# A change to a kernel

A Trainium2 kernel in raw Bass. Each change is traced through the code before it is run; then its result is given, and at the end why.

## The inputs

From the reference program:

~~~python
D_MODEL = 1024
BATCH = 1
SEQ = 256
DEPTH = 1
CHUNK = 64
PLE_DIM = 256
EPS = 1e-6
D_SGU = 1024
SGU_BLOCK = 128
SGU_HEADS = 8
SGU_HEAD_DIM = D_SGU // SGU_HEADS
D_CONV = 1024
CONV_WIDTH = 31
D_POOL = 1024
POOL_WINDOWS = (2, 4, 8, 16)
POOL_GROUPS = len(POOL_WINDOWS)
POOL_GROUP_DIM = D_POOL // POOL_GROUPS
N_BRANCH = 3
D_IN = 2 * D_SGU + 2 * D_CONV + D_POOL + N_BRANCH * D_MODEL
SPLITS = (2 * D_SGU, 2 * D_SGU + 2 * D_CONV, 2 * D_SGU + 2 * D_CONV + D_POOL)
D_FF = -(-8 * D_MODEL // (3 * 256)) * 256
HEAD_DIM = 64
N_HEADS_DIL = 8
N_HEADS_SB = 8
D_DIL = N_HEADS_DIL * HEAD_DIM
D_SB = N_HEADS_SB * HEAD_DIM
D_MIX = D_DIL + D_SB
DILATION_PATTERNS = ((128, 1), (512, 4), (2048, 16))
SB_BLOCK = 128
N_GROUPS = 4
EXPERTS_PER_GROUP = 8
N_EXPERTS = N_GROUPS * EXPERTS_PER_GROUP
TOP_K = 2
D_FF_EXPERT = D_MODEL // 2
MOE_BLOCK = 128
NORM_EPS = 1e-6
_drawn_inputs = setup_inputs
def setup_inputs(seed=0):
    out = dict(first_inputs(seed))
    for name, value in second_inputs(seed + 1).items():
        if name != "x":
            out[name + "_2"] = value
    return out
def setup_inputs(seed=0):
    import zlib
    import numpy as np
    out = dict(_drawn_inputs(seed))
    spreads = {}
    factors = {'g_sgu_v': 3.193,
     'b_sgu_v': 8.0,
     'b_dw': 3.369,
     'b_conv_ln': 6.66,
     'b_ada_2': 3.798,
     'g_mix_2': 8.0,
     'g_dil_out_2': 8.0,
     'g_sb_out_2': 8.0,
     'g_ffn_2': 8.0,
     'g_final_2': 2.873}
    for name, (base, spread) in spreads.items():
        noise = np.random.default_rng([zlib.crc32(name.encode()), seed]).standard_normal(out[name].shape)
        drawn = base * np.exp(spread * noise) if base else spread * noise
        out[name] = __import__('jax').numpy.asarray(drawn.astype(out[name].dtype))
    for name, factor in factors.items():
        out[name] = (out[name] * factor).astype(out[name].dtype)
    return out
~~~

## The kernel

This version passes the check below. Parts that the changes do not touch are left out, as marked.

~~~python
from contextlib import ExitStack
import numpy as np
import concourse.bass as bass
from concourse import mybir
F32 = mybir.dt.float32
F32R = mybir.dt.float32r
I32 = mybir.dt.int32
ALU = mybir.AluOpType
ACTF = mybir.ActivationFunctionType
AX = mybir.AxisListType.X
T = 256
D = 1024
# ... lines 13 to 16 left out
NRAW = 4
NSP = 3
CAP = 32
BIG = 1e30
def constants():
    p = np.arange(128)
    at, parts, n = {}, [], 0
# ... lines 24 to 26 left out
        at[name] = (n, a.shape[1])
# ... lines 28 to 51 left out
    def wait_ge(self, sem, value):
        if value > self.seen.get(id(sem), 0):
            self.eng.wait_ge(sem, value)
            self.seen[id(sem)] = value
    def up(self, sem):
        n = self.count[id(sem)] = self.count.get(id(sem), 0) + 1
        self.latest = sem, n
        return sem
# ... lines 60 to 63 left out
        self.pieces, self.half = pieces, half
def by_columns(r, h):
    return k8(r)[:, :, 128 * h:128 * h + 128]
def by_rows(r, h):
    return r[:, 1024 * h:1024 * h + 1024]
def k8(t):
    return t.rearrange("p (k n) -> p k n", k=8)
def k2(t):
    return t.rearrange("p (k n) -> p k n", k=2)
def k4(t):
    return t.rearrange("p (k n) -> p k n", k=4)
def cols(w, a, n):
    return w[:, a:a + n].rearrange("(k p) n -> p k n", p=128)
def stream_plan(I):
    units, first = [], {}
    def plan(stage, pieces, half=by_columns):
        first.setdefault(stage, len(units))
        units.append(Unit(pieces, half))
    def whole(stage, w, a, half=by_columns):
        plan(stage, [(k8, cols(w, a, 256))], half)
    w_in, w_ff, w_ada, w2 = I["w_in"][0], I["w_ffn_in"][0], I["w_ada_2"][0], I["w_in_2"][0]
# ... lines 85 to 99 left out
    for n in range(4):
        whole("pool_out", I["w_pool_out"][0], 256 * n)
    for n in range(4):
# ... lines 103 to 112 stand in the diff
        whole("ff", w_ff, 256 * n)
        whole("ff", w_ff, 2816 + 256 * n)
        for _ in range(2 if n % 4 == 2 else 1):
            ada_unit()
    for c in range(11):
        if c:
            ada_unit()
# ... lines 120 to 126 stand in the diff
                           ("ks1", 2304, by_columns), ("vs0", 2560, by_rows), ("vs1", 2816, by_rows),
                           ("qd0", 0, by_columns), ("kd0", 512, by_columns), ("qd1", 256, by_columns),
                           ("kd1", 768, by_columns), ("vd0", 1024, by_rows), ("vd1", 1280, by_rows)):
# ... lines 130 to 134 left out
        u.slot = v % NRAW
        u.landed = 16 * sum(len(units[i].pieces) for i in range(u.slot, v + 1, NRAW))
# ... lines 137 to 150 left out
def program(nc, I, out, const_at):
    with ExitStack() as ctx:
        def sem(name):
            return ctx.enter_context(nc.semaphore(name))
        ps = [ctx.enter_context(nc.psum_tensor(f"ps{i}", [128, 512], F32)) for i in range(8)]
        base = (nc.sbuf_base + 31) // 32 * 32
        def at(name, off, n, dt=F32, parts=128):
            assert base + 4 * (off + n) <= nc.sbuf_usable_end, (name, off, n)
            return nc.alloc_sbuf_tensor_at(name, [parts, n], dt, offset=base + 4 * off)[:, :]
        O_X, O_RAW, O_SPL, O_XA, O_XB, O_AR = 3456, 5504, 13696, 25984, 30080, 34176
# ... lines 161 to 166 left out
        ident, ones, mean, iota = c_("ident"), c_("ones"), c_("mean"), c_("iota")
        before, upto = c_("before"), c_("upto")
        X = at("X", O_X, 2048).rearrange("p (t n) -> p t n", t=2)
        COL = at("COL", 2056, 336)
        SM = at("SM", 2392, 640)
        RAW = [at(f"raw{i}", O_RAW + 2048 * i, 2048) for i in range(NRAW)]
        SPH = [at(f"sph{i}", O_SPL + 4096 * i, 2048, F32R) for i in range(NSP)]
        SPLO = [at(f"spl{i}", O_SPL + 4096 * i + 2048, 2048, F32R) for i in range(NSP)]
        XA = tuple(k8(at(n, O_XA + 2048 * i, 2048, F32R)) for i, n in enumerate(("xah", "xal")))
        XB = tuple(k8(at(n, O_XB + 2048 * i, 2048, F32R)) for i, n in enumerate(("xbh", "xbl")))
# ... lines 177 to 182 left out
        def ar(off, n, k=None):
            ar_n[0] += 1
            v = at(f"ar{ar_n[0]}", O_AR + off, n)
            return v if k is None else v.rearrange("p (k n) -> p k n", k=k)
        units, first, ada_at, ff_at, wide_at = stream_plan(I)
# ... lines 188 to 195 left out
        TMP = ar(16880, 1024)
        ZB = ar(6144, 8 * 272, 8)
        WS, WST = ar(0, 1024), ar(1024, 1024)
        BSR, TAB = ar(2048, 1024), ar(3072, 1024)
        SQ = ar(10480, 2048, 8)
        ADA = ar(0, 6144)
# ... lines 202 to 213 stand in the diff
        QK = {kind: ar(6144 + 1024 * n, 1024, 4) for n, kind in enumerate(("qd", "kd", "qs", "ks"))}
        VV = {kind: ar(10240 + 1024 * n, 1024, 2) for n, kind in enumerate(("vd", "vs"))}
        TMPA = at("tmpa", O_XA, 1024)
# ... lines 217 to 260 left out
        cond = small(8)
# ... lines 262 to 272 left out
        raw_sem = [sem(f"d_raw{i}") for i in range(NRAW)]
        slot_sem = [sem(f"d_slot{i}") for i in range(NS)]
        d_x0, d_x1, d_idn, d_cst, d_rows, d_vecs = (sem(n) for n in (
            "d_x0", "d_x1", "d_idn", "d_cst", "d_rows", "d_vecs"))
        d_ws, d_gmp, d_ada, d_gfp, d_p, d_wr, d_gf2, d_gfi, d_out = (sem(n) for n in (
# ... lines 278 to 284 stand in the diff
        x_ok = sem("x_ok")
        X1, X2, X3, X4 = 0, 12, 24, 40
        (n_mm, col_mm, tile0_mm, ws_mm, wsum_mm, mix_mm, mean_mm, pool_mm, wide_mm, xt_mm, mc_mm, mr_mm, sb_mm,
         sbs_mm, sv_mm, di_mm, dt_mm, dv_mm, o_mm, rt_mm, rk_mm, ov_mm, xg_mm, gu_mm, turn_mm,
         down_mm, y_mm) = (
            sem(n) for n in (
# ... lines 291 to 301 stand in the diff
        (blank_ok, dg_ok, col_ok, vst_ok, vn_ok, glu_ok, tap_ok, wst_ok, tab_ok, mix_ok, pools_ok, cc_ok, cn_ok,
         bra_ok, brc_ok, brb_ok, az_ok, ada_ok, ffm_ok, mc_ok, hf_ok, sbm_ok, sbw_ok, os_ok, dim_ok,
# ... lines 304 to 311 left out
        bank_of, taken = {}, {}
        tm_units = [first[s] + n for s, m in (("v", 4), ("w_out", 4), ("ple_gate", 4), ("vs0", 1), ("vs1", 1),
                                              ("vd0", 1), ("vd1", 1), ("w_out_2", 4)) for n in range(m)]
# ... lines 315 to 321 stand in the diff
            return min(2 * n + 3, NFF)
        def head(kind, h):
# ... lines 324 to 330 left out
        def tensor(e):
            w = Seq(e)
            free = [[] for _ in range(8)]
            turn_at, held = [0], set()
            def bank(name):
                i = turn_at[0]
                while i in held:
                    i = (i + 1) % 8
                turn_at[0] = (i + 1) % 8
                bank_of[name] = i
                return i
            def claim(b):
                for s, n in free[b]:
                    w.wait_ge(s, n)
# ... lines 345 to 367 left out
            def product(o, sh, sl, mh, ml, start, stop):
                e.matmul(o, sh, mh, start=start, stop=False)
                e.matmul(o, sh, ml, start=False, stop=False)
                return e.matmul(o, sl, mh, start=False, stop=stop)
            def landed(part, each):
                return lambda k: (act_lo, part_at[part] + each * (k // 2) + each)
            def fm_unit(v, name, xT, ready):
                u = units[v]
                H, L = k8(SPH[u.n % NSP]), k8(SPLO[u.n % NSP])
                b = bank(name)
                claim(b)
                for h in range(2):
                    c = slice(h * 128, h * 128 + 128)
                    w.wait_ge(lo_ok, 2 * u.n + h + 1)
                    for k in range(8):
                        if ready:
                            w.wait_ge(*ready(k))
                        mm = product(ps[b][:, h * 256:h * 256 + 256], H[:, k, c], L[:, k, c], xT[0][:, k, :],
# ... lines 386 to 409 stand in the diff
                return bb
            def token_major(stage, xT, ready):
                bb = [bank((stage, j)) for j in range(4)]
# ... lines 413 to 419 stand in the diff
                H, L = k2(SPH[u.n % NSP]), k2(SPLO[u.n % NSP])
                for k in range(2):
                    w.wait_ge(lo_ok, 2 * u.n + k + 1)
                    for j in range(4):
                        cc, cn = slice((j // 2) * 128, (j // 2) * 128 + 128), slice((j % 2) * 512, (j % 2) * 512 + 512)
                        claim(bb[j])
                        mm = product(ps[bb[j]][:, :], xT[0][:, k, cc], xT[1][:, k, cc], H[:, k, cn], L[:, k, cn],
                                     start and k == 0, stop and k == 1)
                        if stop and k == 1 and j < 3:
                            mm.then_inc(w.up(wide_mm), 1)
                    mm.then_inc(w.up(half_used), 1)
# ... lines 431 to 468 left out
            def mix(i):
# ... lines 470 to 491 left out
            for n in range(12):
# ... lines 493 to 499 left out
                elif n == 10:
                    w.wait_ge(sq_ok, 1)
# ... lines 502 to 508 left out
            w.wait_ge(raw_sem[u.slot], u.landed)
            w.wait_ge(pools_ok, 17)
# ... lines 511 to 519 left out
            for n in range(4):
                b = fm_unit(first["pool_out"] + n, ("brc", n), XA, landed("pool", 2))
                free[b] = [(brc_ok, 2 * n + 2)]
# ... lines 523 to 534 stand in the diff
            for n in range(NFF // 2):
                b = fm_unit(ff_at[n], ("fg", n), XB, landed("norm2", 2))
                free[b] = [(ffa_ok, lead(n))]
                b = fm_unit(ff_at[n] + 1, ("fu", n), XB, None)
# ... lines 539 to 553 stand in the diff
                for j in range(4):
# ... lines 555 to 565 stand in the diff
                for k in range(8):
                    o = (k % 2) * 256 + tt * 128
                    claim(bb[k // 2])
                    mm = e.transpose(ps[bb[k // 2]][:, o:o + 128], X[:, tt, k * 128:k * 128 + 128], ident)
            mm.then_inc(w.up(xt_mm), 1)
# ... lines 571 to 588 stand in the diff
            x_att = landed("norm3", 1)
            def qk(kind):
                b = fm_unit(first[kind], kind, XB, x_att)
                free[b] = [(qkv_ok, qkv_at[kind])]
# ... lines 593 to 605 stand in the diff
                for h in range(4 * g, 4 * g + 4):
                    b = bank(("sb", h))
                    claim(b)
# ... lines 609 to 681 left out
            vv("vd0")
# ... lines 683 to 693 stand in the diff
                claim(b)
# ... lines 695 to 700 left out
                free[b] = [(act_lo, part_at["heads"] + 2 * n + 2)]
# ... lines 702 to 708 stand in the diff
                for k in range(8):
                    o = (k % 2) * 256 + tt * 128
                    claim(bb[k // 2])
                    mm = e.transpose(ps[bb[k // 2]][:, o:o + 128], H2[:, tt, k * 128:k * 128 + 128], ident)
            mm.then_inc(w.up(xt_mm), 1)
# ... lines 714 to 823 left out
        def scalar(e):
# ... lines 825 to 838 left out
            def take(v):
                while begun[0] < next_split(v):
                    split_one()
            def own():
                w.wait_ge(*w.latest)
# ... lines 844 to 853 left out
            def high(bank_name, dst, k0, scale):
                b = bank_of[bank_name]
                for k in range(k0, k0 + 2):
                    v = ps[b][:, (k - k0) * 256:(k - k0) * 256 + 256]
                    if scale:
                        e.activation(dst[0][:, k, :], v, ACTF.Copy, scale=scale(k)).then_inc(w.up(act_hi), 1)
                    else:
                        e.activation(dst[0][:, k, :], v, ACTF.Copy).then_inc(w.up(act_hi), 1)
# ... lines 862 to 933 left out
            for n in range(12):
                v = first["g"] + n
                take(v)
                w.wait_ge(half_used, 2 * units[v].n + 2)
                e.activation(G[:, 2 * n:2 * n + 2, :], k2(ps[bank_of["g", n]]), ACTF.Sigmoid).then_inc(w.up(g_ok), 1)
                if n == 8:
                    w.wait_ge(cc_ok, 1)
                    w.wait_ge(mix_ok, 12)
                    e.activation(SQ, CVO, ACTF.Square).then_inc(w.up(sq_ok), 1)
            w.wait_ge(mean_mm, 2)
            own()
            e.activation(ps[bank_of["var"]][:, 256:512], ps[bank_of["var"]][:, 0:256], ACTF.Sqrt, bias=c_("eps"))\
                .then_inc(w.up(crs_ok), 1)
            def silu(c0):
                w.wait_ge(cn_ok, 2)
                for c in (c0, c0 + 1):
                    e.activation(CVO[:, c, :], CVO[:, c, :], ACTF.Silu, bias=col("b_conv_ln", c),
                                 scale=col("g_conv_ln", c)).then_inc(w.up(silu_ok), 1)
# ... lines 952 to 956 left out
            take(first["pool"])
# ... lines 958 to 963 stand in the diff
            w.wait_ge(silu_ok, 8)
            for n in range(4):
                e.activation(XB[0][:, 2 * n:2 * n + 2, :], CVO[:, 2 * n:2 * n + 2, :], ACTF.Copy)\
                    .then_inc(w.up(act_hi), 1)
            for n in range(4):
                take(first["conv_out"] + n)
                w.wait_ge(half_used, 2 * units[first["pool_out"] + 3].n + 2)
                w.wait_ge(brb_ok, 2 * n + 2)
                e.activation(XA[0][:, 2 * n:2 * n + 2, :], k2(ps[bank_of["brb", n]]), ACTF.Copy)\
# ... lines 973 to 986 stand in the diff
                                     accum_out=ss4[p][:, j:j + 1]).then_inc(w.up(post_ok), 1)
                    w.wait_ge(x_ok, X0 + 6 * tt + 1)
                    root(ssp[p][:, tt:tt + 1], 1.0 / D).then_inc(w.up(post_ok), 1)
# ... lines 990 to 996 stand in the diff
                e.activation(TMP[:, 0:1024], X[:, tt, :], ACTF.Square, accum_out=ss2[:, tt:tt + 1])\
                    .then_inc(w.up(nsq_ok), 1)
                root(ss2[:, tt:tt + 1], 1.0 / D).then_inc(w.up(nsq_ok), 1)
            w.wait_ge(n_mm, 4)
# ... lines 1001 to 1006 stand in the diff
                e.activation(FF[0][:, 2 * n:2 * n + 2, :], k2(ps[bank_of["fu", n]]), ACTF.Copy).then_inc(w.up(ffa_ok), 1)
            for n in range(NFF // 2):
# ... lines 1009 to 1011 left out
                w.wait_ge(half_used, 2 * units[v].n + 2)
                if n >= 2:
                    w.wait_ge(ffm_ok, lead(n - 2))
                e.activation(TMPF[:, h:h + 512], ps[bank_of["fg", n]][:, :], ACTF.Silu).then_inc(w.up(ffa_ok), 1)
                if n:
                    ff_high(n - 1)
# ... lines 1018 to 1051 stand in the diff
            warm(ACTF.Sqrt)
            w.wait_ge(x_ok, X3 + 16)
# ... lines 1054 to 1058 left out
            def qk(kind):
                v, n = first[kind], int(kind[2])
                take(v)
                w.wait_ge(half_used, 2 * units[v].n + 2)
                e.activation(QK[kind[:2]][:, 2 * n:2 * n + 2, :], k2(ps[bank_of[kind]]), ACTF.Copy)\
                    .then_inc(w.up(qkv_ok), 1)
            def vv(kind):
                v, n = first[kind], int(kind[2])
                take(v)
                for tt in range(2):
                    if tt:
                        w.wait_ge(half_used, 2 * units[v].n + 2)
                    else:
# ... lines 1072 to 1082 stand in the diff
                for h in range(4):
                    w.wait_ge(sb_mm, 4 * g + h + 1)
# ... lines 1085 to 1100 left out
            def di_turn(g):
                for h in range(4):
# ... lines 1103 to 1108 stand in the diff
            vv("vs0")
            sb_scores(1)
# ... lines 1111 to 1117 left out
            di_soft(0)
            vv("vd0")
# ... lines 1120 to 1126 stand in the diff
            for n, O in enumerate((OD, OS)):
                for tt in range(2):
                    own()
# ... lines 1130 to 1137 stand in the diff
            for n in range(4):
                w.wait_ge(o_mm, n + 1)
# ... lines 1140 to 1146 stand in the diff
                e.activation(TMPX, X[:, tt, :], ACTF.Square, accum_out=sh[:, tt:tt + 1]).then_inc(w.up(h2s_ok), 1)
                root(sh[:, tt:tt + 1], 1.0 / D).then_inc(w.up(h2s_ok), 1)
            w.wait_ge(xt_mm, 3)
            for n in (0, 2):
                e.activation(HT[:, 2 * n:2 * n + 2, :], k2(ps[bank_of["h2", n]]), ACTF.Copy).then_inc(w.up(ht_ok), 1)
            warm(ACTF.Exp)
            w.wait_ge(htv_ok, 2)
            e.dma_start(GFI, I["g_final_2"].partition_broadcast(128)).then_inc(d_gfi, 16)
# ... lines 1155 to 1159 left out
            def gather(g):
# ... lines 1161 to 1163 left out
                e.activation(XG[g % 2][:, 0:4, :], k4(ps[bank_of["xg", g, 0]]), ACTF.Copy).then_inc(w.up(xga_ok), 1)
# ... lines 1165 to 1181 left out
        def vector(e):
            w = Seq(e)
            tapped = [0, 0, 0]
            def own():
                if w.latest:
                    w.wait_ge(*w.latest)
# ... lines 1188 to 1196 left out
            def low(part, bank_name, dst, k0, scale):
                b = bank_of[bank_name]
                w.wait_ge(act_hi, part_at[part] + k0 + 2)
                for k in range(k0, k0 + 2):
                    v = ps[b][:, (k - k0) * 256:(k - k0) * 256 + 256]
                    own()
                    if scale:
                        e.scalar_tensor_tensor(out=dst[1][:, k, :], in0=v, scalar=scale(k), in1=dst[0][:, k, :],
                                               op0=ALU.mult, op1=ALU.subtract).then_inc(w.up(act_lo), 1)
                    else:
                        e.tensor_tensor(dst[1][:, k, :], v, dst[0][:, k, :], ALU.subtract).then_inc(w.up(act_lo), 1)
# ... lines 1208 to 1218 left out
            def conv(n, pairs=4):
                for _ in range(n):
# ... lines 1221 to 1224 left out
                    acc = ps[bank_of["conv"]][:, 256 * i:256 * i + 256]
# ... lines 1226 to 1282 left out
            def mix(i):
# ... lines 1284 to 1341 left out
            w.wait_ge(g_ok, 12)
            def gated(stage, i, n, done):
                q = G[:, i * 8 + 2 * n:i * 8 + 2 * n + 2, :]
                v = first[stage] + n
                w.wait_ge(half_used, 2 * units[v].n + 2)
# ... lines 1347 to 1349 left out
                e.tensor_tensor(k2(ps[b]) if i else q, q, k2(ps[b]), ALU.mult).then_inc(w.up(done), 1)
                if i:
                    own()
                    e.tensor_tensor(s0 if i == 2 else k2(ps[b]), s0, k2(ps[b]), ALU.add).then_inc(w.up(done), 1)
# ... lines 1354 to 1359 left out
            for n in range(4):
                gated("pool_out", 2, n, brc_ok)
# ... lines 1362 to 1377 stand in the diff
                        c, f = slice(nn * 512, nn * 512 + 512), ps[bank_of[stage, 2 * tt + nn]][:, :]
                        own()
                        e.scalar_tensor_tensor(out=f, in0=f, scalar=s1, in1=grow[:, c], op0=ALU.mult, op1=ALU.mult)\
                            .then_inc(w.up(x_ok), 1)
                        own()
                        e.tensor_tensor(X[:, tt, c], X[:, tt, c], f, ALU.add).then_inc(w.up(x_ok), 1)
# ... lines 1384 to 1388 left out
            def ada(m):
                u = units[ada_at[m]]
# ... lines 1391 to 1402 stand in the diff
                own()
# ... lines 1404 to 1409 stand in the diff
                w.wait_ge(half_used, 2 * units[ff_at[n] + 1].n + 2)
                own()
# ... lines 1412 to 1436 stand in the diff
            w.wait_ge(mc_mm, 1)
            own()
            e.tensor_copy(MC, ps[bank_of["mc"]][:, 0:16]).then_inc(w.up(mc_ok), 1)
            own()
            a = row_at["g_mix_2"][0]
            e.scalar_tensor_tensor(out=MC[:, 8:16], in0=MC[:, 8:16], scalar=1.0, in1=COL[:, a:a + 8], op0=ALU.add,
                                   op1=ALU.mult).then_inc(w.up(mc_ok), 1)
            for tt in range(2):
                diagonal(2, tt, ss3, DG)
            w.wait_ge(n_mm, 6)
            for n in range(4):
                for k in range(2 * n, 2 * n + 2):
                    own()
                    e.tensor_scalar(HF[:, k, :], ps[bank_of["norm3", n]][:, (k % 2) * 256:(k % 2) * 256 + 256],
                                    MC[:, 8 + k:9 + k], MC[:, k:k + 1], ALU.mult, ALU.add).then_inc(w.up(hf_ok), 1)
# ... lines 1452 to 1542 left out
            ends = [(tile0_mm, tile0[first["w_out_2"] + a]) for a in (1, 3)] +\
# ... lines 1544 to 1700 left out
        def gpsimd(e):
# ... lines 1702 to 1710 left out
            for name, (r, n) in row_at.items():
                if r:
                    e.dma_start(rows[r:r + n, 0:128], I[name][0].rearrange("(a b) -> a b", b=128)).then_inc(d_vecs, 16)
# ... lines 1714 to 1717 left out
        def sync(e):
            w = Seq(e)
            e0 = const_at["iota"][0] + const_at["iota"][1]
            def load(a, b):
                for v in range(a, b):
                    u = units[v]
                    if v >= NRAW:
                        old = units[v - NRAW]
# ... lines 1726 to 1732 stand in the diff
                        e.dma_start(view(RAW[u.slot]), src).then_inc(raw_sem[u.slot], 16)
            e.dma_start(X[:, 0, :], I["x"][0, 0:128, :]).then_inc(d_x0, 16)
            e.dma_start(CST[:, 0:e0], I["cst"][:, 0:e0]).then_inc(d_idn, 16)
            e.dma_start(X[:, 1, :], I["x"][0, 128:256, :]).then_inc(d_x1, 16)
# ... lines 1737 to 1740 left out
            e.dma_start(CST[:, e0:cst_w], I["cst"][:, e0:cst_w]).then_inc(d_cst, 16)
# ... lines 1742 to 1776 left out
        Y = SLOT[6][:, 0:2048].rearrange("p (t n) -> p t n", t=2)
# ... lines 1778 to 1809 left out
def general(nc, ctx, I, flag, HT, sums, WL, ring, ps, room):
    X, gate, Y = sums
    TMP, HH = room
# ... lines 1813 to 1865 left out
        for tt in range(2):
            nc.vector.tensor_tensor(Y[:, tt, :], Y[:, tt, :], gate, ALU.mult).then_inc(s_y, 1)
        for tt in range(2):
# ... lines 1869 to 1876 left out
def kernel(**inputs):
# ... lines 1878 to 1880 left out
    arrays, I = {}, {}
    for name in _INS:
        a = np.ascontiguousarray(inputs[name])
        arrays[f"in_{name}"] = a
        I[name] = nc.dram_tensor(f"in_{name}", a.shape, mybir.dt.from_np(a.dtype), kind="ExternalInput").ap()
    cst, at = constants()
    arrays["in_cst"] = cst
    I["cst"] = nc.dram_tensor("in_cst", cst.shape, F32, kind="ExternalInput").ap()
# ... lines 1889 to 1892 left out
~~~

## The check

Each version is built for the chip and then run in the instruction-level simulator with its race detector on. The run must end, and the outputs must be finite and agree with the reference within bounds. A version can fail by a data race, a semaphore race, a deadlock, NaN or inf, wrong values, a read of memory that it has not written, or a refusal by the build. The simulator fills memory that was never written with NaN and refuses most reads of bytes that still belong to an earlier tile. The race detector takes semaphore waits and drains, with what follows from them, as order. Queue order serves between TensorE's matmuls and transposes, except in the row-tile case below; on another engine it does not order a compute instruction's write after an earlier compute instruction's read, whatever the distance. It also counts as data races, when nothing orders them, two engines on one PSUM bank and 32-partition quadrant, reads included; two matmuls from different row tiles of one tiling mode into one bank and quadrant; and two Pool instructions in which different Q7 cores both read or both write the same 16 partitions, the cores being counted from each operand's start partition. A wait on an engine's compute instruction covers its earlier compute instructions. Most reads of SBUF or PSUM bytes last written under another tensor's name are refused, padding included.

## Change 1, to the kernel above

~~~diff
--- before.py
+++ after.py
@@ -103,10 +103,12 @@
         whole("conv_out", I["w_conv_out"][0], 256 * n)
     for n in range(4):
         whole("w_out", I["w_out"][0], 256 * n, by_rows)
+    plan("ple", [(k2, I["w_ple"][0].rearrange("(k p) n -> p k n", p=128))], by_rows)
     ada = []
     def ada_unit():
+        j, half = divmod(len(ada), 2)
         ada.append(len(units))
-        plan("ada", [(k8, cols(w_ada, 256 * (len(ada) - 1), 256))], None)
+        plan("ada", [(k4, cols(w_ada[512 * half:512 * half + 512], 512 * j, 512))], None)
     ff_at, wide_at = [], []
     for n in range(NFF // 2):
         ff_at.append(len(units))
@@ -120,7 +122,6 @@
         wide_at.append(len(units))
         plan("wide", [(k2, I["w_ffn_out"][0][256 * c:256 * c + 256, :].rearrange("(k p) n -> p k n", p=128))],
              by_rows)
-    plan("ple", [(k2, I["w_ple"][0].rearrange("(k p) n -> p k n", p=128))], by_rows)
     for n in range(4):
         whole("ple_gate", I["w_ple_gate"][0], 256 * n, by_rows)
     for stage, a, half in (("qs0", 1536, by_columns), ("qs1", 1792, by_columns), ("ks0", 2048, by_columns),
@@ -202,12 +203,12 @@
         GR = ar(10480, 1024)
         FF = [at(f"ff{p}", O_AR + 6144 + 5632 * p, NFF * 256, F32R).rearrange("p (k n) -> p k n", k=NFF)
               for p in range(2)]
-        PR = at("pr", O_XA, 512).rearrange("p (k n) -> p k n", k=2)
-        PT = tuple(at(f"pt{p}", O_XA + 512 + 512 * p, 512, F32R).rearrange("p (k n) -> p k n", k=2)
+        PR = ar(14704, 512, 2)
+        PT = tuple(at(f"pt{p}", O_AR + 17904 + 512 * p, 512, F32R).rearrange("p (k n) -> p k n", k=2)
                    for p in range(2))
-        GR2 = at("gr2", O_XA + 1536, 1024)
-        TMPF = at("tmpf", O_XA + 2560, 1024)
-        TMPG = ar(6144, 1024)
+        PLE = at("ple", O_XA, 2048).rearrange("p (t n) -> p t n", t=2)
+        GR2 = at("gr2", O_XA + 2048, 1024)
+        TMPF = at("tmpf", O_XA + 3072, 1024)
         o_wr = const_at["mean"][0]
         WR = CST[:, o_wr:o_wr + 288].rearrange("p (k n) -> p k n", k=8)
         MR = ADA[:, 2048:6144].rearrange("p (k n) -> p k n", k=4)
@@ -278,7 +279,7 @@
             "d_ws", "d_gmp", "d_ada", "d_gfp", "d_p", "d_wr", "d_gf2", "d_gfi", "d_out"))
         ROWS, VECS = 16 * 3, 16 * (len(row_at) - 1)
         hi_ok, lo_ok, half_used = sem("hi_ok"), sem("lo_ok"), sem("half_used")
-        parts = (("norm1", 8), ("mix", 4), ("pool", 8), ("conv", 4), ("merge", 4), ("norm2", 8), ("p", 2), ("x2", 8),
+        parts = (("norm1", 8), ("mix", 4), ("pool", 8), ("conv", 4), ("merge", 4), ("p", 2), ("norm2", 8), ("x2", 8),
                  ("norm3", 4), ("heads", 8))
         part_at = {name: sum(n for _, n in parts[:i]) for i, (name, _) in enumerate(parts)}
         act_hi, act_lo = sem("act_hi"), sem("act_lo")
@@ -291,11 +292,11 @@
             "n_mm col_mm tile0_mm ws_mm wsum_mm mix_mm mean_mm pool_mm wide_mm xt_mm mc_mm mr_mm sb_mm sbs_mm sv_mm "
             "di_mm dt_mm dv_mm o_mm rt_mm rk_mm ov_mm xg_mm gu_mm turn_mm down_mm y_mm "
             ).split())
-        (warm_ok, nsq_ok, v_ok, sig_ok, vs_ok, u_ok, z_ok, g_ok, sq_ok, crs_ok, silu_ok, vnorm_ok, post_ok,
+        (warm_ok, nsq_ok, v_ok, sig_ok, vs_ok, u_ok, z_ok, g_ok, sq_ok, crs_ok, silu_ok, vnorm_ok, ple_ok, post_ok,
          cond_ok, ffa_ok, pg_ok, qkv_ok, mr_ok, sba_ok, sbe_ok, die_ok, lp_ok, osq_ok, h2s_ok,
          ht_ok, ge_ok, dd_ok, xga_ok, hsa_ok, ypa_ok, fin_ok) = (
             sem(n) for n in (
-            "warm_ok nsq_ok v_ok sig_ok vs_ok u_ok z_ok g_ok sq_ok crs_ok silu_ok vnorm_ok post_ok cond_ok "
+            "warm_ok nsq_ok v_ok sig_ok vs_ok u_ok z_ok g_ok sq_ok crs_ok silu_ok vnorm_ok ple_ok post_ok cond_ok "
             "ffa_ok pg_ok qkv_ok mr_ok sba_ok sbe_ok die_ok lp_ok osq_ok h2s_ok ht_ok ge_ok dd_ok xga_ok "
             "hsa_ok ypa_ok fin_ok "
             ).split())
@@ -315,7 +316,7 @@
         tile0 = {v: i + 1 for i, v in enumerate(tm_units)}
         qkv_at = {"qs0": 1, "qs1": 2, "ks0": 3, "ks1": 4, "vs0": 6, "vs1": 8, "qd0": 9, "kd0": 10, "qd1": 11,
                   "kd1": 12, "vd0": 14, "vd1": 16}
-        N_ADA = 8 * len(ada_at)
+        N_ADA = 4 * len(ada_at)
         def lead(n):
             return max(1, 2 * n)
         def behind(n):
@@ -386,24 +387,22 @@
                                      xT[1][:, k, :], k == 0, k == 7)
                     mm.then_inc(w.up(half_used), 1)
                 return b
-            def tm_unit(v, outs, bb, xT, ready):
+            def tm_unit(v, outs, bb, xT, ready, last=False):
                 u = units[v]
                 H, L = k8(SPH[u.n % NSP]), k8(SPLO[u.n % NSP])
                 for b in bb:
                     claim(b)
-                for h in range(2):
+                for tt, h in ((0, 0), (0, 1), (1, 0), (1, 1)) if last else ((0, 0), (1, 0), (0, 1), (1, 1)):
                     w.wait_ge(lo_ok, 2 * u.n + h + 1)
-                    for tt in range(2):
-                        c = slice(tt * 128, tt * 128 + 128)
-                        for k in range(4 * h, 4 * h + 4):
-                            if ready:
-                                w.wait_ge(*ready(k))
-                            mm = product(outs[tt], xT[0][:, k, c], xT[1][:, k, c], H[:, k, :], L[:, k, :], k == 0,
-                                         k == 7)
-                        if tt:
-                            mm.then_inc(w.up(half_used), 1)
-                        elif h:
-                            mm.then_inc(w.up(tile0_mm), 1)
+                    c = slice(tt * 128, tt * 128 + 128)
+                    for k in range(4 * h, 4 * h + 4):
+                        if ready:
+                            w.wait_ge(*ready(k))
+                        mm = product(outs[tt], xT[0][:, k, c], xT[1][:, k, c], H[:, k, :], L[:, k, :], k == 0, k == 7)
+                    if tt:
+                        mm.then_inc(w.up(half_used), 1)
+                    elif h:
+                        mm.then_inc(w.up(tile0_mm), 1)
             def tm_pair(v, name, xT, ready):
                 bb = [bank((*name, tt) if isinstance(name, tuple) else (name, tt)) for tt in range(2)]
                 tm_unit(v, [ps[b][:, 0:256] for b in bb], bb, xT, ready)
@@ -413,7 +412,7 @@
                 for n in range(4):
                     nn, h = n // 2, n % 2
                     tm_unit(first[stage] + n, [ps[bb[tt * 2 + nn]][:, h * 256:h * 256 + 256] for tt in range(2)],
-                            [bb[nn], bb[2 + nn]], xT, ready)
+                            [bb[nn], bb[2 + nn]], xT, ready, n == 3)
                 return bb
             def wide(v, bb, xT, start, stop):
                 u = units[v]
@@ -523,12 +522,30 @@
             for n in range(4):
                 b = fm_unit(first["conv_out"] + n, ("brb", n), XB, landed("conv", 1))
                 free[b] = [(act_lo, part_at["merge"] + n + 1)]
+            b = bank("pt")
+            claim(b)
+            w.wait_ge(d_p, 16)
+            for tt in range(2):
+                for k in range(2):
+                    o = k * 256 + tt * 128
+                    mm = e.transpose(ps[b][:, o:o + 128], PR[:, tt, k * 128:k * 128 + 128], ident)
+            mm.then_inc(w.up(xt_mm), 1)
+            free[b] = [(act_lo, part_at["p"] + 2)]
             bb = token_major("w_out", XA, landed("merge", 1))
             for j in range(4):
                 free[bb[j]] = [(x_ok, X1 + 6 * (j // 2) + 4 + 2 * (j % 2))]
+            held.update(bb)
+            b2 = [bank(("ple", j)) for j in range(4)]
+            w.wait_ge(act_lo, part_at["p"] + 2)
+            wide(first["ple"], b2, PT, True, True)
+            for j in range(4):
+                free[b2[j]] = [(ple_ok, j + 1)]
+            held.clear()
+            held.update(b2)
             bb = norm("norm2", 1, V[:, 0, :])
             for n in range(4):
                 free[bb[n]] = [(act_lo, part_at["norm2"] + 2 * n + 2)]
+            held.clear()
             ab = bank("ada")
             taken["ada"] = list(free[ab])
             held.add(ab)
@@ -539,15 +556,6 @@
                 free[b] = [(ffm_ok, behind(n))]
             bb = [bank(("f", j)) for j in range(4)]
             held.update(bb)
-            b = bank("pt")
-            claim(b)
-            w.wait_ge(d_p, 16)
-            for tt in range(2):
-                for k in range(2):
-                    o = k * 256 + tt * 128
-                    mm = e.transpose(ps[b][:, o:o + 128], PR[:, tt, k * 128:k * 128 + 128], ident)
-            mm.then_inc(w.up(xt_mm), 1)
-            free[b] = [(act_lo, part_at["p"] + 2)]
             for c in range(11):
                 w.wait_ge(ffm_ok, behind(c))
                 wide(wide_at[c], bb, [f[:, 2 * c:2 * c + 2, :] for f in FF], c == 0, c == 10)
@@ -555,11 +563,23 @@
                     free[bb[j]] = [(x_ok, X2 + 6 * (j // 2) + 4 + 2 * (j % 2))] if c == 10 else []
             held.discard(ab)
             free[ab] = [(ada_ok, N_ADA)]
-            b2 = [bank(("ple", j)) for j in range(4)]
-            w.wait_ge(act_lo, part_at["p"] + 2)
-            wide(first["ple"], b2, PT, True, True)
+            b = bank("mc")
+            claim(b)
+            w.wait_ge(ada_ok, N_ADA)
+            for j in range(16):
+                mm = e.matmul(ps[b][:, j:j + 1], ADA[:, 128 * j:128 * j + 128], ones[:, 0:1], start=True, stop=True)
+            mm.then_inc(w.up(mc_mm), 1)
+            free[b] = [(mc_ok, 1)]
+            def spread(*blocks):
+                for j in blocks:
+                    b = bank(("mr", j))
+                    claim(b)
+                    e.matmul(ps[b][:, :], ones, ADA[:, 2048 + 512 * j:2560 + 512 * j], start=True, stop=True)\
+                        .then_inc(w.up(mr_mm), 1)
+                    free[b] = [(mr_ok, j + 1)]
+            spread(0, 1, 2)
             held.clear()
-            held.update(b2)
+            turn_at[0] = bb[0]
             bb = [bank(("x2", n)) for n in range(4)]
             for tt in range(2):
                 w.wait_ge(x_ok, X2 + 6 * tt + 6)
@@ -571,18 +591,9 @@
             for n in range(4):
                 free[bb[n]] = [(act_lo, part_at["x2"] + 2 * n + 2)]
             for n in range(4):
-                for tt, b in enumerate(tm_pair(first["ple_gate"] + n, ("gate", n), XA, landed("x2", 2))):
-                    free[b] = [(pg_ok, 2 * n + tt + 1)]
-            for j in range(4):
-                free[b2[j]] = [(x_ok, X3 + 4 * (2 * (j % 2) + 1) + 2 * (j // 2) + 2)]
-            held.clear()
-            b = bank("mc")
-            claim(b)
-            w.wait_ge(ada_ok, N_ADA)
-            for j in range(16):
-                mm = e.matmul(ps[b][:, j:j + 1], ADA[:, 128 * j:128 * j + 128], ones[:, 0:1], start=True, stop=True)
-            mm.then_inc(w.up(mc_mm), 1)
-            free[b] = [(mc_ok, 1)]
+                for tt, b in enumerate(tm_pair(first["ple_gate"] + n, ("gate", n), XB, landed("x2", 2))):
+                    free[b] = [(x_ok, X3 + 4 * n + 2 * tt + 2)]
+            spread(3, 4, 5, 6)
             bb = norm("norm3", 2, DG)
             for n in range(4):
                 free[bb[n]] = [(hf_ok, 2 * n + 2)]
@@ -593,13 +604,6 @@
             def vv(kind):
                 for tt, b in enumerate(tm_pair(first[kind], kind, XB, x_att)):
                     free[b] = [(qkv_ok, qkv_at[kind] - 1 + tt)]
-            def spread(n):
-                for j in (2 * n, 2 * n + 1):
-                    b = bank(("mr", j))
-                    claim(b)
-                    e.matmul(ps[b][:, :], ones, ADA[:, 2048 + 512 * j:2560 + 512 * j], start=True, stop=True)\
-                        .then_inc(w.up(mr_mm), 1)
-                    free[b] = [(mr_ok, j + 1)]
             def sb_scores(g):
                 w.wait_ge(qkv_ok, qkv_at[f"qs{g}"])
                 w.wait_ge(qkv_ok, qkv_at[f"ks{g}"])
@@ -683,11 +687,9 @@
             di_turn(0)
             vv("vd1")
             di_values(0)
-            spread(0)
+            spread(7)
             di_turn(1)
             di_values(1)
-            spread(1)
-            spread(2)
             w.wait_ge(dga_ok, 1)
             for n in range(4):
                 b = bank(("o", n))
@@ -702,7 +704,6 @@
             bb = token_major("w_out_2", XA, landed("heads", 2))
             for j in range(4):
                 free[bb[j]] = [(x_ok, X4 + 2 * j + 2)]
-            spread(3)
             bb = [bank(("h2", n)) for n in range(4)]
             for tt in range(2):
                 w.wait_ge(h2_ok, 4 * tt + 3)
@@ -958,6 +959,8 @@
             for g in range(4):
                 w.wait_ge(pool_mm, g + 1)
                 high(("pool", g), XA, 2 * g, lambda k: col("s_pool", k))
+            w.wait_ge(pools_ok, 17)
+            e.dma_start(PR, I["p"][0, 0].rearrange("(t p) d -> p t d", p=128)).then_inc(d_p, 16)
             for n in range(4):
                 take(first["pool_out"] + n)
             w.wait_ge(half_used, 2 * units[first["sgu_out"] + 3].n + 2)
@@ -973,14 +976,17 @@
                     .then_inc(w.up(act_hi), 1)
             w.wait_ge(half_used, 2 * units[first["sgu_out"] + 3].n + 2)
             e.dma_start(GR, I["g_mix_post"][0].partition_broadcast(128)).then_inc(d_gmp, 16)
+            w.wait_ge(xt_mm, 1)
+            high("pt", PT, 0, None)
             for n in range(4):
                 take(first["w_out"] + n)
+            take(first["ple"])
             w.wait_ge(az_ok, 1)
             e.dma_start(ADA[0:1, :], I["b_ada_2"]).then_inc(d_ada, 16)
-            def post_norm(p, stage, ends, tmp, X0):
+            def post_norm(p, stage, ends, tmp, X0, order):
                 warm(ACTF.Sqrt)
                 for tt in range(2):
-                    for j in (2 * tt, 2 * tt + 1):
+                    for j in order[tt]:
                         w.wait_ge(*ends[j])
                         own()
                         e.activation(tmp[:, 0:512], ps[bank_of[stage, j]][:, :], ACTF.Square,
@@ -990,7 +996,7 @@
             def tm_ends(stage):
                 v = [first[stage] + 1, first[stage] + 3]
                 return [(tile0_mm, tile0[a]) for a in v] + [(half_used, 2 * units[a].n + 2) for a in v]
-            post_norm(0, "w_out", tm_ends("w_out"), TMP, X1)
+            post_norm(0, "w_out", tm_ends("w_out"), TMP, X1, ((0, 2, 1), (3,)))
             for tt in range(2):
                 w.wait_ge(x_ok, X1 + 6 * tt + 6)
                 own()
@@ -1001,6 +1007,11 @@
             for n in range(4):
                 high(("norm2", n), XB, 2 * n, lambda k: col("g_ffn_pre", k))
             e.activation(cond, COL[:, row_at["c_2"][0]:row_at["c_2"][0] + 8], ACTF.Silu).then_inc(w.up(cond_ok), 1)
+            ends = [(wide_mm, j + 1) for j in range(3)] + [(half_used, 2 * units[first["ple"]].n + 2)]
+            for j in range(4):
+                w.wait_ge(*ends[j])
+                e.activation(PLE[:, j // 2, (j % 2) * 512:(j % 2) * 512 + 512], ps[bank_of["ple", j]][:, :], ACTF.Copy)\
+                    .then_inc(w.up(ple_ok), 1)
             w.wait_ge(act_lo, part_at["norm2"] + 8)
             def ff_high(n):
                 w.wait_ge(ffm_ok, lead(n))
@@ -1018,34 +1029,33 @@
                 if n == 1:
                     own()
                     e.dma_start(GR2, I["g_ffn_post"][0].partition_broadcast(128)).then_inc(d_gfp, 16)
-                    e.dma_start(PR, I["p"][0, 0].rearrange("(t p) d -> p t d", p=128)).then_inc(d_p, 16)
                 take(v + 1)
             ff_high(NFF // 2 - 1)
-            w.wait_ge(xt_mm, 1)
-            high("pt", PT, 0, None)
             for c in range(11):
                 if c:
                     take(wide_at[c] - 1)
                 take(wide_at[c])
-            take(first["ple"])
             last = 2 * units[wide_at[10]].n + 2
-            post_norm(1, "f", [(wide_mm, j + 1) for j in range(3)] + [(half_used, last)], TMPF, X2)
+            post_norm(1, "f", [(wide_mm, j + 4) for j in range(3)] + [(half_used, last)], TMPF, X2, ((0, 1), (2, 3)))
             w.wait_ge(xt_mm, 2)
             for n in range(4):
-                high(("x2", n), XA, 2 * n, None)
+                high(("x2", n), XB, 2 * n, None)
+            def spread(*blocks):
+                for j in blocks:
+                    w.wait_ge(mr_mm, j + 1)
+                    e.activation(ADA[:, 2048 + 512 * j:2560 + 512 * j], ps[bank_of["mr", j]][:, :], ACTF.Copy)\
+                        .then_inc(w.up(mr_ok), 1)
+            spread(0, 1, 2)
             for n in range(4):
                 v = first["ple_gate"] + n
                 take(v)
                 for tt in range(2):
-                    o = (n % 2) * 512 + tt * 256
                     if tt:
                         w.wait_ge(half_used, 2 * units[v].n + 2)
                     else:
                         w.wait_ge(tile0_mm, tile0[v])
-                    if n > 1:
-                        w.wait_ge(x_ok, X3 + 4 * (n - 2) + 4)
-                    e.activation(TMPG[:, o:o + 256], ps[bank_of["gate", n, tt]][:, 0:256], ACTF.Sigmoid)\
-                        .then_inc(w.up(pg_ok), 1)
+                    sg = ps[bank_of["gate", n, tt]][:, 0:256]
+                    e.activation(sg, sg, ACTF.Sigmoid).then_inc(w.up(pg_ok), 1)
             w.wait_ge(mean_mm, 2)
             e.dma_start(WR[:, :, 0:4], I["w_group_2"][0].rearrange("(p k) n -> p k n", k=8)).then_inc(d_wr, 16)
             e.dma_start(WR[:, :, 4:36], I["w_expert_2"][0].rearrange("(p k) n -> p k n", k=8)).then_inc(d_wr, 16)
@@ -1072,11 +1082,6 @@
                         w.wait_ge(tile0_mm, tile0[v])
                     e.activation(VV[kind[:2]][:, tt, 256 * n:256 * n + 256], ps[bank_of[kind, tt]][:, 0:256],
                                  ACTF.Copy).then_inc(w.up(qkv_ok), 1)
-            def spread(n):
-                for j in (2 * n, 2 * n + 1):
-                    w.wait_ge(mr_mm, j + 1)
-                    e.activation(ADA[:, 2048 + 512 * j:2560 + 512 * j], ps[bank_of["mr", j]][:, :], ACTF.Copy)\
-                        .then_inc(w.up(mr_ok), 1)
             def sb_scores(g):
                 LB = L4[2 * g + 1]
                 w.wait_ge(act_lo, part_at["norm3"] + 4)
@@ -1103,6 +1108,7 @@
                     w.wait_ge(dt_mm, 4 * g + h + 1)
                     e.activation(L4[2 * g + 1][:, h, :], ps[bank_of["dt", g, h]][:, 0:384], ACTF.Copy)\
                         .then_inc(w.up(lp_ok), 1)
+            spread(3, 4, 5, 6)
             for kind in ("qs0", "qs1", "ks0", "ks1"):
                 qk(kind)
             sb_scores(0)
@@ -1120,7 +1126,7 @@
             di_soft(1)
             di_turn(0)
             vv("vd1")
-            spread(0)
+            spread(7)
             di_turn(1)
             warm(ACTF.Sqrt)
             w.wait_ge(od_ok, 4)
@@ -1130,8 +1136,6 @@
                     e.activation(TMPA[:, 0:512], O[:, tt, :], ACTF.Square,
                                  accum_out=sso[:, 2 * n + tt:2 * n + tt + 1]).then_inc(w.up(osq_ok), 1)
             root(sso, 1.0 / 512).then_inc(w.up(osq_ok), 1)
-            spread(1)
-            spread(2)
             w.wait_ge(dv_mm, 2)
             w.wait_ge(dga_ok, 1)
             e.dma_start(GF2, I["g_ffn_2"][0].partition_broadcast(128)).then_inc(d_gf2, 16)
@@ -1140,7 +1144,6 @@
                 high(("o", n), XA, 2 * n, lambda k: col("g_dil_out_2", k) if k < 4 else col("g_sb_out_2", k - 4))
             for n in range(4):
                 take(first["w_out_2"] + n)
-            spread(3)
             for tt in range(2):
                 w.wait_ge(x_ok, X4 + 4 * tt + 4)
                 own()
@@ -1362,16 +1365,17 @@
             for n in range(4):
                 gated("conv_out", 1, n, brb_ok)
                 low_bank("merge", n, bank_of["brb", n], XA)
+            low("p", "pt", PT, 0, None)
             own()
             e.memset(ADA, 0.0).then_inc(w.up(az_ok), 1)
             def post_norm(p, stage, grow, d_g):
                 for tt in range(2):
                     s1 = ssp[p][:, tt:tt + 1]
-                    w.wait_ge(post_ok, 6 * p + 3 * tt + 2)
+                    w.wait_ge(post_ok, 6 * p + ((2, 5) if p else (3, 5))[tt])
                     own()
                     e.tensor_tensor(s1, ss4[p][:, 2 * tt:2 * tt + 1], ss4[p][:, 2 * tt + 1:2 * tt + 2], ALU.add)\
                         .then_inc(w.up(x_ok), 1)
-                    w.wait_ge(post_ok, 6 * p + 3 * tt + 3)
+                    w.wait_ge(post_ok, 6 * p + ((3, 6) if p else (4, 6))[tt])
                     invert(s1, x_ok)
                     w.wait_ge(d_g, 16)
                     for nn in range(2):
@@ -1391,12 +1395,13 @@
                 w.wait_ge(raw_sem[u.slot], u.landed)
                 w.wait_ge(cond_ok, 1)
                 w.wait_ge(d_ada, 16)
-                row, acc = ADA[:, 256 * m:256 * m + 256], ps[bank_of["ada"]][:, 256 * (m % 2):256 * (m % 2) + 256]
+                row, acc = ADA[:, 512 * (m // 2):512 * (m // 2) + 512], ps[bank_of["ada"]][:, :]
                 for b, n in taken["ada"]:
                     w.wait_ge(b, n)
-                for k in range(8):
-                    own()
-                    e.scalar_tensor_tensor(out=acc if k < 7 else row, in0=k8(RAW[u.slot])[:, k, :], scalar=cond[:, k:k + 1],
+                for i in range(4):
+                    k = 4 * (m % 2) + i
+                    own()
+                    e.scalar_tensor_tensor(out=acc if k < 7 else row, in0=k4(RAW[u.slot])[:, i, :], scalar=cond[:, k:k + 1],
                                            in1=acc if k else row, op0=ALU.mult, op1=ALU.add).then_inc(w.up(ada_ok), 1)
             def ff_low(n):
                 w.wait_ge(ffa_ok, behind(n))
@@ -1404,6 +1409,9 @@
                 e.tensor_tensor(FF[1][:, 2 * n:2 * n + 2, :], k2(ps[bank_of["fu", n]]), FF[0][:, 2 * n:2 * n + 2, :],
                                 ALU.subtract).then_inc(w.up(ffm_ok), 1)
             m = 0
+            while ada_at[m] < ff_at[1]:
+                ada(m)
+                m += 1
             for n in range(NFF // 2):
                 f = ps[bank_of["fu", n]][:, :]
                 w.wait_ge(ffa_ok, lead(n))
@@ -1412,25 +1420,22 @@
                 e.tensor_tensor(f, f, TMPF[:, (n % 2) * 512:(n % 2) * 512 + 512], ALU.mult).then_inc(w.up(ffm_ok), 1)
                 if n:
                     ff_low(n - 1)
-                while m < len(ada_at) and ada_at[m] < (ff_at + wide_at)[n + 1]:
+                while m < len(ada_at) and ada_at[m] < (ff_at + wide_at[:2])[n + 2]:
                     ada(m)
                     m += 1
             ff_low(NFF // 2 - 1)
-            low("p", "pt", PT, 0, None)
-            for c in range(1, 11):
+            while m < len(ada_at):
                 ada(m)
                 m += 1
             post_norm(1, "f", GR2, d_gfp)
             for n in range(4):
-                low("x2", ("x2", n), XA, 2 * n, None)
-            w.wait_ge(half_used, 2 * units[first["ple"]].n + 2)
+                low("x2", ("x2", n), XB, 2 * n, None)
             for n in range(4):
                 for tt in range(2):
-                    o = (n % 2) * 512 + tt * 256
-                    v = ps[bank_of["ple", 2 * tt + n // 2]][:, (n % 2) * 256:(n % 2) * 256 + 256]
+                    v = ps[bank_of["gate", n, tt]][:, 0:256]
                     w.wait_ge(pg_ok, 2 * n + tt + 1)
                     own()
-                    e.tensor_tensor(v, v, TMPG[:, o:o + 256], ALU.mult).then_inc(w.up(x_ok), 1)
+                    e.tensor_tensor(v, v, PLE[:, tt, n * 256:n * 256 + 256], ALU.mult).then_inc(w.up(x_ok), 1)
                     own()
                     e.tensor_tensor(X[:, tt, n * 256:n * 256 + 256], X[:, tt, n * 256:n * 256 + 256], v, ALU.add)\
                         .then_inc(w.up(x_ok), 1)
@@ -1726,7 +1731,7 @@
                         if old.half:
                             w.wait_ge(lo_ok, 2 * old.n + 2)
                         elif v - NRAW in ada_at:
-                            w.wait_ge(ada_ok, 8 * ada_at.index(v - NRAW) + 8)
+                            w.wait_ge(ada_ok, 4 * ada_at.index(v - NRAW) + 4)
                         else:
                             w.wait_ge(pool_mm, 4)
                     for view, src in u.pieces:
~~~

### Trace

1. The diff, in order.
- `stream_plan`: the "ple" unit moves to just after w_out. `ada_unit` streams [512 rows, 512 columns] pieces.
- Layout: PR goes to arena 14704..15216 and PT to 17904..18928. PLE, GR2 and TMPF sit at O_XA +0, +2048 and +3072. TMPG is gone.
- `parts` puts "p" before "norm2". `ple_ok` is new, and N_ADA becomes 4 per unit.
- `tm_unit` gets `last`, used for n == 3 in `token_major`.
- TensorE: the pt transposes and the ple product come before norm2. The mc product and `spread(0, 1, 2)` come before x2, with `turn_at[0] = bb[0]`. Gates read XB and are freed by x_ok. The other spreads move.
- ScalarE: d_p load, pt high and PLE copies come early, `post_norm` takes an order, gates are in place in PSUM, and spreads move.
- VectorE: low("p") is early, post_ok numbers change, `ada` takes 4 steps, and the ada schedule and gate product change.
- Sync: the ada wait is 4 per unit.

2. Does the ada sum survive the new pieces? RAW holds 2048 = 4 x 512 words. For m=0, k=0..3: k=0 adds `row` (the bias) and writes acc. For m=1, k=4..7: k=7 writes row 0..512. The last, m=23, has j=11 and columns 5632..6144. The unit count is 11 + 3 (n=2, 6, 10) + 10 = 24, so N_ADA = 96. Each `own()` orders the chain. Sync's 4i+4 matches. Closed.

3. Are the post_ok numbers right with order ((0,2,1),(3,))? Increments: j0→1, j2→2, j1→3, root→4, j3→5, root→6. VectorE waits on 3, 4, 5, 6. For p=1 they are 6+2, 6+3, 6+5, 6+6. Both match.

4. Does `last` break tile0 or half_used? The order is (0,0), (0,1) with tile0_mm, then (1,0) and (1,1) with half_used each. Half 0 is released only after (1,0), when tt=0 has finished with it. The two groups open in a unit lie in different banks. It holds.

5. Who writes PR and PT before they are read? The ScalarE queue's DMA fills PR after pools_ok 17, and TensorE waits d_p 16. PT high waits xt_mm 1, PT low waits act_hi, and the wide product waits act_lo part_at["p"]+2. FF[1] spans 11776..17408 and covers PR, but VectorE's `ff_low` comes after low("p"), which follows the transposes through act_hi. PT lies beyond FF. Any earlier users of 17904..18928 would be in lines left out, so nothing is claimed of them.

6. Is PLE safe over XA? The copies wait wide_mm 1 and up. That TensorE increment comes after the w_out products that read XA. TMPF and GR2 lie beside PLE, not inside it. f uses wide_mm 4..6 after ple's 1..3. Consistent.

7. Banks around norm2: let w_out take t..t+3 (mod 8). With these held, ple takes t+4..t+7. Holding ple's, norm2 takes t..t+3 and waits x_ok up to X1+12, which VectorE reaches from post_ok alone. Then "ada" = t+4, with `taken` = (ple_ok, 1), satisfied after the first PLE copy. fg0 = t+5 waits ple_ok 2. This does not block.

8. Banks from ff to gate. NFF = 2816/128 = 22, so 22 fg/fu banks rotate through the seven without t+4: t+5, t+6, t+7, t, t+1, t+2, t+3. 22 mod 7 = 1, so f takes t+6, t+7, t, t+1. With those held, mc = t+2, mr0 = t+3, mr1 = t+4 and mr2 = t+5. After `held.clear()` and `turn_at[0] = bb[0]`, x2 takes t+6, t+7, t, t+1, and the turn stands at t+2. The first gate pair is ("gate",0,0) = t+2 and ("gate",0,1) = t+3.

9. What frees t+2? After the mc product TensorE records `free[b] = [(mc_ok, 1)]`. `tm_unit` runs `for b in bb: claim(b)` before any matmul of the unit, and `claim` waits on each pair in free. So TensorE waits mc_ok 1 before gate 0. For mr0, ScalarE's `spread(0, 1, 2)` comes before its gate loop, so mr_ok 1 does arrive.

10. Who raises mc_ok to 1? VectorE, in `e.tensor_copy(MC, ps[bank_of["mc"]][:, 0:16]).then_inc(w.up(mc_ok), 1)`. That line follows the gate loop on VectorE. The last hunk there ends inside that loop at old line 1436, and `w.wait_ge(mc_mm, 1)` is the next printed line. The copy was not moved, although the product on TensorE was. Before it, VectorE must pass `w.wait_ge(pg_ok, 2 * n + tt + 1)`, starting with 1.

11. Can pg_ok 1 come without gate 0? ScalarE increments it only after `w.wait_ge(tile0_mm, tile0[v])` for first["ple_gate"]. tile0_mm for that unit comes from the tt=0, h=1 matmul behind the claim. The ring is: TensorE waits mc_ok 1 (VectorE), VectorE waits pg_ok 1 (ScalarE), ScalarE waits tile0_mm (TensorE).

12. Does this depend on the rotation? With nothing held, four gate pairs take eight successive banks, so every bank is claimed by a gate unless x2 has already claimed the mc bank. In that case x2 would wait mc_ok 1, and x2 too is needed before pg_ok 1. The ring remains for any t. In the old order mc was taken after the gates, so no gate stood behind it.

13. Could the new ada schedule stop things earlier? At n=0 VectorE takes adas placed before ff_at[2]. These loads need releases of units four back, such as the split of u0, which ScalarE, the TensorE products and the splits supply without ffm beyond n. The index n+2 ends at 12 in a list of 13. No ring is seen there.

14. Weighing: the sums, counts and PLE overlaps hold on the printed lines, and earlier owners of PT's bytes cannot be judged. The ring of steps 9 to 11 is met on every schedule at the first ple_gate unit, so the forecast is a deadlock.

Verdict before the run: it deadlocks (chance of passing: 3 in 100).

### Result

The version deadlocked.

~~~text
DeadlockException: Deadlock detected!
simulate(): machine quiescent with 29 timeline(s) still parked — deadlock:
  core 0 I-10928: parked on SemWait { wait: SyncWait { sync_type: semaphore, id: 127, ant_name: Some("hi_ok"), wait_mode: sem_ge_imm, wait_value: Some(171), wait_reg: None }, receive_overhead_ns: 35 }
  core 0 I-11228: parked on SemWait { wait: SyncWait { sync_type: semaphore, id: 128, ant_name: Some("lo_ok"), wait_mode: sem_ge_imm, wait_value: Some(172), wait_reg: None }, receive_overhead_ns: 0 }
  core 0 I-4214: parked on SemWait { wait: SyncWait { sync_type: semaphore, id: 211, ant_name: Some("mc_ok"), wait_mode: sem_ge_imm, wait_value: Some(1), wait_reg: None }, receive_overhead_ns: 12 }
[cut]
~~~

## Trying a fix

Steps 9 to 11 found this ring: the parked wait for mc_ok 1 is TensorE's claim, while VectorE's copy stands behind pg_ok. The hi_ok 171 and lo_ok 172 waits likely follow from it; the message is cut. The copy must precede the gate loop.

~~~diff
--- before.py
+++ after.py
@@ -1431,4 +1431,7 @@
             for n in range(4):
                 low("x2", ("x2", n), XB, 2 * n, None)
+            w.wait_ge(mc_mm, 1)
+            own()
+            e.tensor_copy(MC, ps[bank_of["mc"]][:, 0:16]).then_inc(w.up(mc_ok), 1)
             for n in range(4):
                 for tt in range(2):
@@ -1440,7 +1443,4 @@
                     e.tensor_tensor(X[:, tt, n * 256:n * 256 + 256], X[:, tt, n * 256:n * 256 + 256], v, ALU.add)\
                         .then_inc(w.up(x_ok), 1)
-            w.wait_ge(mc_mm, 1)
-            own()
-            e.tensor_copy(MC, ps[bank_of["mc"]][:, 0:16]).then_inc(w.up(mc_ok), 1)
             own()
             a = row_at["g_mix_2"][0]
~~~

The mc product precedes the x2 transposes, so mc_mm 1 is raised before VectorE leaves its x2 lows; mc_ok 1 then needs no gate. The counts stay the same, and the own() before MC's second step waits on a later x_ok, which covers the copy. The risk is what the first run never reached: PSUM rotation through attention, `spread(3, 4, 5, 6)` and `spread(7)`, and left-out waits on mr_ok. No printed line shows a fault there. Chance of passing: 80 in 100.

The patched version passed the check.

The run confirms that copying `mc` before the gate loop breaks the ring, and that the moved banks, spreads and counts pass the check; the patched version was not run on a chip. The patch cures the fault and gives up no part of the change. Only the copy moves: MC's second step stays after the gates, and `mc` is freed by mc_ok 1. The tie to hi_ok and lo_ok was a guess, marked as likely.

## Why change 1 failed

The deciding rule comes from the code: a bank claim waits for the semaphore of the bank's last reader, so that reader must not stand behind work that follows the claim. Before the change TensorE issued `mc` after the gates and VectorE copied it after them, in one order. The Trainium skill's page "Debugging Trainium Hangs" lists unsatisfiable semaphore waits as a cause. A chip would hang too (not run).

The trace in hindsight. The forecast was right, and by the real cause. Steps 9 to 11 decided it. The rotation in step 8 recounts correctly: 22 takes over seven banks, `mc` at t+2 and the first gate at t+2.

Step 7 is false in "which VectorE reaches from post_ok alone": VectorE's `post_norm` also has `w.wait_ge(d_g, 16)`, and it follows `low("p", "pt", PT, 0, None)`, which waits on act_hi.

Step 5 left earlier owners of PT's bytes open, and step 13 rested partly on left-out split lines. The patched version keeps both the PT placement and the ada schedule, so the result settles those doubts for this check.

To carry over. When a product that takes a PSUM bank is moved earlier on TensorE, find the instruction that raises the semaphore freeing that bank. Check that its engine reaches it without waiting, directly or through another engine, on any TensorE work that comes after the bank's next claim.
